# Scratch-slot choice for the last two squared-activation tiles between the output projection and the Winograd up projection

A Trainium2 kernel in Tile, reviewed for correctness before it was run.

## The reference

~~~python
import jax, jax.numpy as jnp
from jax import lax
import numpy as np
D_MODEL = 2048
BATCH = 1
SEQ = 512
DEPTH = 1
POOL_WINDOWS = (2, 4, 8, 16)
POOL_GROUPS = 4
POOL_GROUP_DIM = D_MODEL // 16
POOL_WIDTH = POOL_GROUPS * POOL_GROUP_DIM
GDN_HEAD_DIM = 128
GDN_HEADS = (3 * D_MODEL // 8) // GDN_HEAD_DIM
GDN_WIDTH = GDN_HEADS * GDN_HEAD_DIM
GDN_CONV = 4
GDN_CHUNK = 64
LRU_BLOCK_DIM = 128
LRU_WIDTH = D_MODEL - POOL_WIDTH - GDN_WIDTH
LRU_BLOCKS = LRU_WIDTH // LRU_BLOCK_DIM
LRU_CONV = 4
LRU_C = 8.0
IN_SIZES = (POOL_WIDTH, GDN_WIDTH, GDN_WIDTH, GDN_WIDTH, GDN_WIDTH, GDN_HEADS, GDN_HEADS, LRU_WIDTH, LRU_WIDTH)
IN_COLS = POOL_WIDTH + 4 * GDN_WIDTH + 2 * GDN_HEADS + 2 * LRU_WIDTH
D_FF = 3 * D_MODEL
FFN_CONV = 3
EPS = 1e-6
kernel_name = 'hymba_pool_gdn_rglru_convffn'
def rmsnorm(x, w):
    xf = x.astype(jnp.float32)
    y = xf * lax.rsqrt(jnp.mean(xf * xf, axis=-1, keepdims=True) + EPS)
    return (y * w.astype(jnp.float32)).astype(x.dtype)
def l2norm(t):
    return t * lax.rsqrt(jnp.sum(t * t, axis=-1, keepdims=True) + EPS)
def causal_dwconv(x, w):
    k = w.shape[0]
    return lax.conv_general_dilated(
        x, w[:, None, :].astype(x.dtype), window_strides=(1,), padding=[(k - 1, 0)],
        dimension_numbers=('NWC', 'WIO', 'NWC'), feature_group_count=x.shape[-1])
def split_points():
    return np.cumsum(np.array(IN_SIZES))[:-1].tolist()
def pool_mixer(u, w, b, scale):
    bsz, s, _ = u.shape
    uf = u.astype(jnp.float32).reshape(bsz, s, POOL_GROUPS, POOL_GROUP_DIM)
    cs = jnp.cumsum(uf, axis=1)
    pos = jnp.arange(s)
    outs = []
    for g, win in enumerate(POOL_WINDOWS):
        c = cs[:, :, g]
        lag = jnp.pad(c, ((0, 0), (win, 0), (0, 0)))[:, :s]
        cnt = jnp.minimum(pos + 1, win).astype(jnp.float32)[None, :, None]
        outs.append((c - lag) / cnt - uf[:, :, g])
    d = jnp.stack(outs, axis=2).astype(u.dtype)
    y = jnp.einsum('bsgc,gcd->bsgd', d, w) + b
    return y.reshape(bsz, s, POOL_WIDTH) * scale
def gated_deltanet(q, k, v, z, a, bt, conv_w, a_log, dt_bias, norm_w):
    bsz, s, _ = q.shape
    H, Dh, C = GDN_HEADS, GDN_HEAD_DIM, GDN_CHUNK
    N = s // C
    out_dtype = z.dtype
    qkv = jax.nn.silu(causal_dwconv(jnp.concatenate([q, k, v], axis=-1), conv_w)).astype(jnp.float32)
    q, k, v = jnp.split(qkv, 3, axis=-1)
    def heads(t):
        return t.reshape(bsz, N, C, H, Dh).transpose(0, 3, 1, 2, 4)
    def per_head(t):
        return t.reshape(bsz, N, C, H).transpose(0, 3, 1, 2)
    q = l2norm(heads(q)) * (Dh ** -0.5)
    k = l2norm(heads(k))
    v = heads(v)
    beta = jax.nn.sigmoid(per_head(bt.astype(jnp.float32)))
    g = -jnp.exp(a_log.astype(jnp.float32)) * jax.nn.softplus(a.astype(jnp.float32) + dt_bias.astype(jnp.float32))
    g = jnp.cumsum(per_head(g), axis=-1)
    causal = jnp.tril(jnp.ones((C, C), dtype=bool))
    strict = jnp.tril(jnp.ones((C, C), dtype=bool), -1)
    decay = jnp.exp(jnp.where(causal, g[..., :, None] - g[..., None, :], -jnp.inf))
    kk = jnp.einsum('bhncd,bhnsd->bhncs', k, k)
    m = jnp.where(strict, beta[..., None] * kk * decay, 0.0) + jnp.eye(C, dtype=jnp.float32)
    rhs = jnp.concatenate([k * (beta * jnp.exp(g))[..., None], v * beta[..., None]], axis=-1)
    wu = lax.linalg.triangular_solve(m, rhs, left_side=True, lower=True)
    w_c, u_c = wu[..., :Dh], wu[..., Dh:]
    attn = jnp.einsum('bhncd,bhnsd->bhncs', q, k) * decay
    g_last = g[..., -1]
    q_dec = q * jnp.exp(g)[..., None]
    k_dec = k * jnp.exp(g_last[..., None] - g)[..., None]
    def step(state, xs):
        qd, kd, wc, uc, at, gl = xs
        v_new = uc - jnp.einsum('bhcd,bhde->bhce', wc, state)
        o = jnp.einsum('bhcd,bhde->bhce', qd, state) + jnp.einsum('bhcs,bhse->bhce', at, v_new)
        state = state * jnp.exp(gl)[..., None, None] + jnp.einsum('bhcd,bhce->bhde', kd, v_new)
        return state, o
    xs = tuple(jnp.moveaxis(t, 2, 0) for t in (q_dec, k_dec, w_c, u_c, attn, g_last))
    s0 = jnp.zeros((bsz, H, Dh, Dh), jnp.float32)
    _, o = lax.scan(step, s0, xs)
    o = o.transpose(1, 0, 3, 2, 4).reshape(bsz, s, H, Dh)
    zf = z.astype(jnp.float32).reshape(bsz, s, H, Dh)
    o = o * lax.rsqrt(jnp.mean(o * o, axis=-1, keepdims=True) + EPS) * norm_w.astype(jnp.float32) * jax.nn.silu(zf)
    return o.reshape(bsz, s, GDN_WIDTH).astype(out_dtype)
def rglru_mixer(xb, gate, conv_w, conv_b, wa, ba, wx, bx, lam):
    bsz, s, _ = xb.shape
    xc = causal_dwconv(xb, conv_w) + conv_b
    xh = xc.reshape(bsz, s, LRU_BLOCKS, LRU_BLOCK_DIM)
    r = jax.nn.sigmoid((jnp.einsum('bshc,hcd->bshd', xh, wa).reshape(bsz, s, LRU_WIDTH) + ba).astype(jnp.float32))
    i = jax.nn.sigmoid((jnp.einsum('bshc,hcd->bshd', xh, wx).reshape(bsz, s, LRU_WIDTH) + bx).astype(jnp.float32))
    log_a = -LRU_C * r * jax.nn.softplus(-lam.astype(jnp.float32))
    a = jnp.exp(log_a)
    mult = jnp.sqrt(-jnp.expm1(2.0 * log_a))
    pos = jnp.arange(s)[None, :, None]
    mult = jnp.where(pos == 0, 1.0, mult)
    b_in = mult * i * xc.astype(jnp.float32)
    def combine(lhs, rhs):
        return (lhs[0] * rhs[0], rhs[0] * lhs[1] + rhs[1])
    _, h = lax.associative_scan(combine, (a, b_in), axis=1)
    y = h * jax.nn.gelu(gate.astype(jnp.float32))
    return y.astype(xb.dtype)
def conv_ffn(h, w_up, conv_w, w_down):
    up = h @ w_up
    gate, val = jnp.split(up, 2, axis=-1)
    gate = causal_dwconv(gate, conv_w)
    return (jax.nn.gelu(gate) * val) @ w_down
def setup_inputs(seed: int = 0) -> dict:
    key = jax.random.key(seed)
    ks = jax.random.split(key, 24)
    f32 = jnp.float32
    L = DEPTH
    nrm = lambda k, shape, sc: jax.random.normal(k, shape, f32) * sc
    gain = lambda k, shape: 1.0 + 0.02 * jax.random.normal(k, shape, f32)
    dt = jnp.exp(jax.random.uniform(ks[8], (L, GDN_HEADS), f32, np.log(1e-3), np.log(1e-1)))
    a0 = jax.random.uniform(ks[17], (L, LRU_WIDTH), f32, 0.9, 0.999) ** (1.0 / LRU_C)
    return {
        'x': nrm(ks[0], (BATCH, SEQ, D_MODEL), 1.0),
        'norm1_w': gain(ks[1], (L, D_MODEL)),
        'w_in': nrm(ks[2], (L, D_MODEL, IN_COLS), D_MODEL ** -0.5),
        'pool_w': nrm(ks[3], (L, POOL_GROUPS, POOL_GROUP_DIM, POOL_GROUP_DIM), POOL_GROUP_DIM ** -0.5),
        'pool_b': nrm(ks[4], (L, POOL_GROUPS, POOL_GROUP_DIM), 0.01),
        'pool_scale': 0.5 + 0.05 * jax.random.normal(ks[5], (L, POOL_WIDTH), f32),
        'gdn_conv_w': nrm(ks[6], (L, GDN_CONV, 3 * GDN_WIDTH), GDN_CONV ** -0.5),
        'gdn_a_log': jnp.log(jax.random.uniform(ks[7], (L, GDN_HEADS), f32, 1.0, 16.0)),
        'gdn_dt_bias': dt + jnp.log(-jnp.expm1(-dt)),
        'gdn_norm_w': gain(ks[9], (L, GDN_HEAD_DIM)),
        'lru_conv_w': nrm(ks[10], (L, LRU_CONV, LRU_WIDTH), LRU_CONV ** -0.5),
        'lru_conv_b': nrm(ks[11], (L, LRU_WIDTH), 0.01),
        'lru_wa': nrm(ks[12], (L, LRU_BLOCKS, LRU_BLOCK_DIM, LRU_BLOCK_DIM), LRU_BLOCK_DIM ** -0.5),
        'lru_ba': nrm(ks[13], (L, LRU_WIDTH), 0.01),
        'lru_wx': nrm(ks[14], (L, LRU_BLOCKS, LRU_BLOCK_DIM, LRU_BLOCK_DIM), LRU_BLOCK_DIM ** -0.5),
        'lru_bx': nrm(ks[15], (L, LRU_WIDTH), 0.01),
        'lru_lambda': jnp.log(a0 / (1.0 - a0)),
        'w_out': nrm(ks[16], (L, D_MODEL, D_MODEL), D_MODEL ** -0.5),
        'norm2_w': gain(ks[18], (L, D_MODEL)),
        'ffn_up': nrm(ks[19], (L, D_MODEL, 2 * D_FF), D_MODEL ** -0.5),
        'ffn_conv_w': nrm(ks[20], (L, FFN_CONV, D_FF), FFN_CONV ** -0.5),
        'ffn_down': nrm(ks[21], (L, D_FF, D_MODEL), D_FF ** -0.5),
        'final_norm_w': gain(ks[22], (D_MODEL,)),
    }
def reference(x, norm1_w, w_in, pool_w, pool_b, pool_scale, gdn_conv_w, gdn_a_log, gdn_dt_bias,
              gdn_norm_w, lru_conv_w, lru_conv_b, lru_wa, lru_ba, lru_wx, lru_bx, lru_lambda,
              w_out, norm2_w, ffn_up, ffn_conv_w, ffn_down, final_norm_w):
    cuts = split_points()
    for l in range(DEPTH):
        h = rmsnorm(x, norm1_w[l])
        proj = h @ w_in[l]
        u_pool, q, k, v, z, a, bt, xr, gr = jnp.split(proj, cuts, axis=-1)
        y_pool = pool_mixer(u_pool, pool_w[l], pool_b[l], pool_scale[l])
        y_gdn = gated_deltanet(q, k, v, z, a, bt, gdn_conv_w[l], gdn_a_log[l], gdn_dt_bias[l], gdn_norm_w[l])
        y_lru = rglru_mixer(xr, gr, lru_conv_w[l], lru_conv_b[l], lru_wa[l], lru_ba[l],
                            lru_wx[l], lru_bx[l], lru_lambda[l])
        mixed = jnp.concatenate([y_pool.astype(x.dtype), y_gdn.astype(x.dtype), y_lru.astype(x.dtype)], axis=-1)
        x = x + mixed @ w_out[l]
        x = x + conv_ffn(rmsnorm(x, norm2_w[l]), ffn_up[l], ffn_conv_w[l], ffn_down[l])
    return rmsnorm(x, final_norm_w)
_drawn_inputs = setup_inputs
def setup_inputs(seed=0):
    import zlib
    import numpy as np
    out = dict(_drawn_inputs(seed))
    spreads = {}
    factors = {'norm1_w': 3.662,
     'pool_b': 64.0,
     'gdn_norm_w': 6.837,
     'lru_conv_b': 2.936,
     'lru_ba': 64.0,
     'lru_bx': 64.0,
     'norm2_w': 11.508,
     'final_norm_w': 7.944,
     'pool_scale': 6.437}
    for name, (base, spread) in spreads.items():
        noise = np.random.default_rng([zlib.crc32(name.encode()), seed]).standard_normal(out[name].shape)
        drawn = base * np.exp(spread * noise) if base else spread * noise
        out[name] = __import__('jax').numpy.asarray(drawn.astype(out[name].dtype))
    for name, factor in factors.items():
        out[name] = (out[name] * factor).astype(out[name].dtype)
    return out
~~~

## The kernel before

This version deadlocked:

~~~text
DeadlockException: Deadlock detected!
Tile sq15_6465 (needed by I-6466, InstActivation from kernel.py::761) is waiting for a slot of tag 'acc14' of pool 'ffn' (bufs=1); all of that tag's slots are held by xp7_5334.
Tile rb2_6746 (needed by I-6747, InstDMACopy from kernel.py::977) is waiting for a slot of tag 'r1' of pool 'ffn' (bufs=2); all of that tag's slots are held by rb0_6253, rb1_6495.
If the tiles on a line above must be live at the same time, raise bufs= for their tag or give some of them another tag.
  line 1109, in kernel: with tile.TileContext(nc, schedule_with_timeline_sim=True) as tc:
~~~

Parts that the change does not touch are left out, as marked.

~~~python
from contextlib import ExitStack
import numpy as np
import concourse.bass as bass
import concourse.tile as tile
from concourse import mybir
F32 = mybir.dt.float32
F32R = mybir.dt.float32r
BF16 = mybir.dt.bfloat16
I32 = mybir.dt.int32
AF = mybir.ActivationFunctionType
ALU = mybir.AluOpType
AX = mybir.AxisListType
PSUM = bass.MemoryType.PSUM
DRAM = bass.MemoryType.DRAM
P = 128
S = 512
D = 2048
KT = D // P
NC = S // P
H = 6
NB = 6
NG = 4
WINS = (2, 4, 8, 16)
NFF = 48
EPS = 1e-6
NT = 11
NW = 4
_W = [("gcw", 72), ("lcw", 24), ("lcb", 6), ("lba", 6), ("lbx", 6), ("lam", 6), ("pb", 4), ("psc", 4),
      ("gnw", 1), ("fcw", 144), ("n2", 16), ("nf", 16)]
COL = {}
# ... lines 31 to 34 left out
NPRM = _o
U0, Q0, K0, V0, Z0, A0, XR0, GR0 = 0, 512, 1280, 2048, 2816, 3584, 3596, 4364
COL0 = {"u": U0, "q": Q0, "k": K0, "v": V0, "z": Z0, "xr": XR0, "gr": GR0}
ORDER = []
# ... lines 39 to 42 left out
UNITS = [(_k, _i, COL0[_k] + P * _i) for _k, _i in ORDER]
NU = len(UNITS)
KORDER = [0, 1, 2, 3] + [10 + i for i in range(6)] + [4 + i for i in range(6)]
HT, HK = S // 2, KT // 2
BLOCKS, SUMS = ["a11", "a12", "a22"], ["s3", "s1", "s2", "s4"]
DORD = [d + 8 * i for d in range(8) for i in range(2)]
G = 2
T_R, T_S, T_T = 0.216, 0.218, 0.109
INV_WAIT = 22.0
DOWN_GAP = 1.2
ND = 4
NWARM = 14
Y1, Y2, Y3 = 2.2, 2.8, 2.2
MANUAL = {mybir.EngineType.PE, mybir.EngineType.SP}
def bc(ap, n):
    return ap.unsqueeze(2).broadcast_to([ap.shape[0], ap.shape[1], n])
class Body:
# ... lines 60 to 90 left out
    def rsqrt(self, out, a, tag, n, iters=3):
        nc = self.nc
        y = self.sm.tile([P, n], F32, tag=f"rs_y{n}", name=f"{tag}_y", bufs=3)
        t = self.sm.tile([P, n], F32, tag=f"rs_t{n}", name=f"{tag}_t", bufs=3)
# ... lines 95 to 101 left out
    def softplus(self, pool, out, x, n, tag, sign=1.0):
        nc = self.nc
        ab = pool.tile([P, n], F32, tag=f"{tag}a", name=f"{tag}_abs")
        u = pool.tile([P, n], F32, tag=f"{tag}u", name=f"{tag}_u")
        s = pool.tile([P, n], F32, tag=f"{tag}s", name=f"{tag}_s")
        z = pool.tile([P, n], F32, tag=f"{tag}z", name=f"{tag}_z")
# ... lines 108 to 121 left out
    def token_rstd(self, ssum, pool, tag, out):
        nc = self.nc
        n = ssum.shape[1] // P
        pt = self.aux.tile([P, S], F32, tag="aux", name=f"ps_{tag}")
# ... lines 126 to 128 left out
        ms = pool.tile([P, n], F32, tag=f"ms{n}", name=f"ms_{tag}")
        nc.vector.tensor_scalar(ms, pt[:, 0:n], 1.0 / D, EPS, op0=ALU.mult, op1=ALU.add)
        rt = pool.tile([P, n], F32, tag=f"rt{n}", name=f"rt_{tag}")
        self.rsqrt(rt, ms, tag, n)
        yield 3.5
        ps = self.aux.tile([P, S], F32, tag="aux", name=f"{tag}_ps")
# ... lines 135 to 138 left out
    def prep(self, src, name, pre="w"):
        nc = self.nc
        raw = self.wp.tile([P, 1024], F32, tag="raw", name=f"raw_{name}", bufs=3)
        nc.sync.dma_start(out=raw, in_=src)
        pool, n = (self.wp, NW) if pre == "w" else (self.wd, ND)
        hi = pool.tile([P, 1024], F32R, tag=pre + "hi", name=f"hi_{name}", bufs=n)
        lo = pool.tile([P, 1024], F32R, tag=pre + "lo", name=f"lo_{name}", bufs=n)
# ... lines 146 to 168 left out
    def square_into(self, ssum, x, pool, d, tag, bufs, eng):
# ... lines 170 to 173 left out
        sq = pool.tile([P, ssum.shape[1]], F32, tag=tag, name=f"sq{d}", bufs=bufs)
        nc.scalar.activation(sq, x, AF.Square)
        eng.tensor_tensor(out=ssum, in0=ssum, in1=sq, op=ALU.add)
    def split(self, x, n, name, scale=None):
        nc = self.nc
        h = self.ap_.tile([P, S], F32R, tag=f"ah{n}", name=f"{name}h{n}")
        l = self.ap_.tile([P, S], F32R, tag=f"al{n}", name=f"{name}l{n}")
# ... lines 181 to 188 left out
    def run(self):
        tc, nc, io = self.tc, self.nc, self.io
        with ExitStack() as ctx:
            pool = lambda name, **k: ctx.enter_context(tc.tile_pool(name=name, **k))
# ... lines 193 to 200 left out
            self.prmt = cp.tile([P, NPRM], F32, name="prmt")
            cst = cp.tile([P, 4, P], F32, name="cst")
# ... lines 203 to 206 left out
    def psum(self, name):
        return self.mm.tile([P, S], F32, tag="mm", name=name)
    def auxt(self, name):
        return self.aux.tile([P, NC, P], F32, tag="aux", name=name)
    def tmp(self, name, shape=None, dt=F32):
        return self.tp.tile(shape or [P, S], dt, tag="t", name=name, bufs=NT)
# ... lines 213 to 215 left out
    def in_phase(self):
        tc, nc, io = self.tc, self.nc, self.io
        with ExitStack() as ctx:
            pool = lambda name, **k: ctx.enter_context(tc.tile_pool(name=name, **k))
# ... lines 220 to 230 left out
            wab2 = [self.gp.tile([P, 8, P], F32R, tag=("LT", "T")[i], name=f"wab2_{i}", bufs=1) for i in range(2)]
# ... lines 232 to 236 left out
            n1 = g1.tile([P, KT], F32, name="n1")
# ... lines 238 to 281 left out
            self.rstd = g1.tile([P, S], F32, name="rstd1b")
            self.rcnt = g1.tile([P, NG, 16], F32, name="rcnt")
# ... lines 284 to 289 left out
            for n in range(2, NU):
# ... lines 291 to 294 left out
                else:
                    out_w[n + 2 - NU] = [self.prep_half(io["w_out"][DORD[n + 2 - NU]], 0, f"o{n + 2 - NU}")]
                self.start(n, ps)
                if n == NU - 3:
                    for b in range(NB):
                        self.ensure(lambda: 10 + b in self.y)
                        t = self.gp.tile([P, S], F32, tag=("kbT", "qT")[b % 2], name=f"yr{b}", bufs=(4, 3)[b % 2])
                        nc.sync.dma_start(out=t, in_=self.y[10 + b])
                        self.y[10 + b] = t
            for d in range(2):
                out_w[d].append(self.prep_half(io["w_out"][DORD[d]], 1, f"o{d}"))
            self.ah, self.al = [], []
            def take(kt):
# ... lines 308 to 317 left out
            assert not self.cos
            self.out_w = [None, None] + [self.prep_unit(io["w_out"][DORD[d]], f"o{d}") for d in (2, 3)]
    def start(self, n, ps):
        kind, i, _ = UNITS[n]
# ... lines 322 to 349 left out
    def gdn_gates(self, ssum, psab):
        nc, g1, io = self.nc, self.g1, self.io
        n = NC * H
        sel = g1.tile([P, 12], F32, name="sel")
        nc.sync.dma_start(out=sel, in_=io["sel"])
        hb = g1.tile([P, 2, H], F32, name="hb")
# ... lines 356 to 361 left out
        pst = self.aux.tile([P, S], F32, tag="aux", name="ps_ab")
# ... lines 363 to 368 left out
        t3 = lambda nm: g1.tile([P, NC, H], F32, name=nm)
        f2 = lambda t: t.rearrange("p c h -> p (c h)")
        beta, g, x, ea = t3("beta"), t3("g"), t3("gx"), g1.tile([P, 1, H], F32, name="ea")
# ... lines 372 to 378 left out
        psg = self.aux.tile([P, S], F32, tag="aux", name="ps_g")
# ... lines 380 to 382 left out
        G = g1.tile([P, 2, NC, H], F32, name="G")
        nc.vector.tensor_copy(G.rearrange("p a c h -> p (a c h)"), psg[:, 0:2 * n])
        eG = g1.tile([P, 2, NC, H], F32, name="eG")
# ... lines 386 to 396 left out
    def gdn_front(self, kind, h, ps):
# ... lines 398 to 407 left out
        else:
            yield from self.wait(lambda: has(h - 2, "at") if kind == "k" else has(h - 3, "o"))
            t = gp.tile([P, S], F32, tag=f"{kind}T", name=f"{kind}T{h}", bufs=3 if kind == "q" else 2)
# ... lines 411 to 417 left out
        if kind == "v":
            bv = gp.tile([P, NC, P], F32, tag="bv", name=f"bv{h}", bufs=2)
# ... lines 420 to 423 left out
        ss = gp.tile([P, NC], F32, tag=f"ss_{kind}", name=f"ss_{kind}{h}", bufs=2)
# ... lines 425 to 427 left out
        r = gp.tile([P, NC], F32, tag=f"r_{kind}", name=f"r_{kind}{h}", bufs=4)
        self.rsqrt(r, ss, f"r_{kind}{h}", NC)
        if kind == "q":
# ... lines 431 to 436 left out
            at = gp.tile([P, NC, P], F32, tag="at", name=f"at{h}", bufs=2)
# ... lines 438 to 440 left out
        br = gp.tile([P, NC], F32, tag="br", name=f"br{h}", bufs=2)
# ... lines 442 to 444 left out
        dr = gp.tile([P, NC], F32, tag="dr", name=f"dr{h}", bufs=2)
        nc.vector.tensor_tensor(out=dr, in0=r, in1=self.eD[:, :, h], op=ALU.mult)
        kd = gp.tile([P, NC - 1, P], F32, tag="kd", name=f"kd{h}", bufs=4)
# ... lines 448 to 452 left out
        ft = gp.tile([P, NC, P], F32, tag="ft", name=f"ft{h}", bufs=2)
# ... lines 454 to 462 left out
        kbT = gp.tile([P, NC, P], F32, tag="kbT", name=f"kbT{h}", bufs=4)
# ... lines 464 to 467 left out
        if "LT" not in pr:
            pr["LT"] = gp.tile([P, 2 * NC, P], F32, tag="LT", name=f"LT{h // 2}", bufs=1)
# ... lines 470 to 474 left out
    def gdn_pair(self, p):
# ... lines 476 to 478 left out
        LT = self.pr[p]["LT"]
        d1 = self.dr.tile([4, 2 * NC, 32, 32], F32, tag="d1", name=f"d1_{p}", bufs=2)
# ... lines 481 to 483 left out
        ll = gp.tile([32, 32, 32], F32, tag="T", name=f"ll{p}", bufs=1)
        nc.gpsimd.dma_start(out=ll.rearrange("p s c -> p (s c)"), in_=d1.rearrange("b n s c -> (b n) (s c)"))
        tl = gp.tile([32, 32, 32], F32, tag="tl", name=f"tl{p}", bufs=1)
        nc.gpsimd.memset(tl, 0.0)
        nc.gpsimd.memset(tl.rearrange("p s c -> p (s c)")[:, 0:1024:33], 1.0)
        tm = gp.tile([32, 256], F32, tag="tm", name=f"tm{p}", bufs=1)
# ... lines 490 to 497 left out
        d2 = self.dr.tile([4, 2 * NC, 32, 32], F32, tag="d2", name=f"d2_{p}", bufs=2)
        nc.gpsimd.dma_start(out=d2.rearrange("b n s c -> (b n) (s c)"), in_=tl.rearrange("p s c -> p (s c)"))
        T = gp.tile([P, 2 * NC, P], F32, tag="T", name=f"T{p}", bufs=1)
# ... lines 501 to 506 left out
        TT = gp.tile([P, 2 * NC, P], F32, tag="TT", name=f"TT{p}", bufs=1)
# ... lines 508 to 513 left out
    def tri_inverse(self, h, LT, T, TT):
        nc = self.nc
        for lev in (32, 64):
# ... lines 517 to 519 left out
            X = self.tmp(f"X{h}_{lev}", [P, NC, P])
# ... lines 521 to 535 left out
    def gdn_scan(self, h):
# ... lines 537 to 541 left out
        mo = gp.tile([P, NC], F32, tag="mo", name=f"mo{h}", bufs=2)
        sq = self.tmp(f"sqo{h}", [P, NC, P])
        st = None
        small = lambda tag, nm: self.tp.tile([P, P], F32, tag=tag, name=nm, bufs=3 if tag == "st" else 2)
# ... lines 546 to 582 left out
        t = gp.tile([P, NC], F32, tag="mo2", name=f"mo2{h}", bufs=2)
# ... lines 584 to 586 left out
        fac = gp.tile([P, NC], F32, tag="fac", name=f"fac{h}", bufs=2)
# ... lines 588 to 594 left out
        yt = self.yp.tile([P, S], F32, name=f"y_gdn{h}")
# ... lines 596 to 605 left out
    def lru_consts(self):
        nc, g1 = self.nc, self.g1
        n = NB
        sp = g1.tile([P, n], F32, name="lsp")
        self.softplus(g1, sp, self.prmt[:, COL["lam"]:COL["lam"] + n], n, "spl", sign=-1.0)
        self.sc, self.nsc = g1.tile([P, n], F32, name="lsc"), g1.tile([P, n], F32, name="lnsc")
        nc.vector.tensor_scalar(self.sc, sp, -8.0, None, op0=ALU.mult)
        nc.vector.tensor_scalar(self.nsc, sp, 8.0, None, op0=ALU.mult)
    def lru_front(self, b, ps):
# ... lines 615 to 619 left out
        self.conv(x1, xc, "lcw", b, 4, bias=self.prm("lcb", b))
        w2 = self.tmp(f"w2_{b}", [P, 2, 2 * P], F32R)
        self.parts(wl.rearrange("p a c -> p (a c)"), w2[:, 0, :], w2[:, 1, :])
        xh, xl = self.tmp(f"xch{b}", dt=F32R), self.tmp(f"xcl{b}", dt=F32R)
        self.parts(xc, xh, xl)
        yield 12.0
        gates = []
        for gi, bn in enumerate(("lba", "lbx")):
            pg = self.aux.tile([P, S], F32, tag="aux", name=f"ps_l{b}_{gi}")
            self.mm3(pg, w2[:, 0, :], w2[:, 1, :], slice(gi * P, gi * P + P), xh, xl, True, True)
            self.now += 3 * T_R
            t = self.tmp(f"lg{b}_{gi}")
            nc.scalar.activation(t, pg, AF.Sigmoid, bias=self.prm(bn, b))
            gates.append(t)
        r, i = gates
        nc.gpsimd.tensor_tensor(out=i, in0=i, in1=xc, op=ALU.mult)
        a = self.tmp(f"la{b}")
        nc.scalar.activation(a, r, AF.Exp, scale=self.sc[:, b:b + 1])
        nc.scalar.activation(r, r, AF.Tanh, scale=self.nsc[:, b:b + 1])
        a2 = self.tmp(f"la2{b}")
        nc.gpsimd.tensor_tensor(out=a2, in0=a, in1=a, op=ALU.mult)
        nc.vector.scalar_tensor_tensor(out=a2, in0=a2, scalar=1.0, in1=r, op0=ALU.add, op1=ALU.mult)
        nc.scalar.activation(a2, a2, AF.Sqrt)
        nc.vector.memset(a2[:, 0:1], 1.0)
        nc.vector.tensor_tensor(out=i, in0=i, in1=a2, op=ALU.mult)
        hh = self.tmp(f"lh{b}")
        nc.vector.tensor_tensor_scan(out=hh, data0=a, data1=i, initial=0.0, op0=ALU.mult, op1=ALU.add)
        self.lh[b] = hh
    def lru_gate(self, b, ps):
        nc = self.nc
        x1 = self.evac(ps, f"gr{b}")
        nc.scalar.activation(x1, x1, AF.Gelu_apprx_tanh)
        yield from self.wait(lambda: b in self.lh)
        yl = self.tmp(f"yl{b}")
        nc.vector.tensor_tensor(out=yl, in0=self.lh[b], in1=x1, op=ALU.mult)
        y = self.dr.tile([P, S], F32, name=f"y_lru{b}")
        nc.gpsimd.dma_start(out=y, in_=yl)
        self.y[10 + b] = y
    def pool_mixer(self, g, ps):
        nc = self.nc
        win = WINS[g]
        wp = self.tmp(f"wp{g}", [P, P])
        nc.sync.dma_start(out=wp, in_=self.io["w_pool"][:, g, :])
        u = self.evac(ps, f"u{g}")
        s, k = u, 1
        while k < win:
            s2 = self.tmp(f"pl{g}_{k}")
            nc.scalar.copy(out=s2[:, :k], in_=s[:, :k])
            nc.vector.tensor_tensor(out=s2[:, k:], in0=s[:, k:], in1=s[:, :S - k], op=ALU.add)
            s, k = s2, 2 * k
        d = self.tmp(f"pd{g}")
        nc.vector.scalar_tensor_tensor(out=d, in0=s, scalar=1.0 / win, in1=u, op0=ALU.mult, op1=ALU.subtract)
        nc.vector.tensor_tensor(out=d[:, :win], in0=s[:, :win], in1=self.rcnt[:, g, :win], op=ALU.mult)
        nc.vector.tensor_tensor(out=d[:, :win], in0=d[:, :win], in1=u[:, :win], op=ALU.subtract)
        w2 = self.tmp(f"wp2_{g}", [P, 2, P], F32R)
        self.parts(wp, w2[:, 0, :], w2[:, 1, :])
        dh, dl = self.tmp(f"pdh{g}", dt=F32R), self.tmp(f"pdl{g}", dt=F32R)
        self.parts(d, dh, dl)
        yield 9.0
        pp = self.aux.tile([P, S], F32, tag="aux", name=f"ps_p{g}")
        self.mm3(pp, w2[:, 0, :], w2[:, 1, :], slice(0, P), dh, dl, True, True)
        self.now += 3 * T_R
        y = self.gp.tile([P, S], F32, tag=("kT", "ft")[g % 2], name=f"y_pool{g}", bufs=2)
        nc.vector.tensor_scalar(y, pp, self.prm("pb", g), self.prm("psc", g), op0=ALU.add, op1=ALU.mult)
        self.y[g] = y
    def out_phase(self):
        tc, nc, io = self.tc, self.nc, self.io
        with ExitStack() as ctx:
            pool = lambda name, **k: ctx.enter_context(tc.tile_pool(name=name, **k))
            g2 = pool("g2", bufs=1)
            ep = self.ep = pool("ffn", bufs=1)
            def acc_tiles(src, nm):
                acc, acc2 = [], []
                for d in range(0, KT, 2):
                    t = ep.tile([P, 2, S], F32, tag=f"acc{d}", name=f"{nm}{d}")
                    nc.sync.dma_start(out=t, in_=src(d))
                    acc2.append(t)
                    acc += [t[:, 0, :], t[:, 1, :]]
                return acc, acc2
            xp = []
            for p in range(HK):
                t = ep.tile([P, 2, S], F32, tag=f"acc{2 * p}", name=f"xp{p}")
                nc.sync.dma_start(out=t, in_=io["xT"].rearrange("q (i k) s -> q k i s", i=2)[:, p])
                xp.append(t)
            acc = lambda d: xp[d % HK][:, d // HK, :]
            x1d = self.dr.tile([P, KT, S], F32, name="x1d")
            ssum = g2.tile([P, S], F32, tag="ssum", name="ssum2")
            rstd = g2.tile([P, S], F32, tag="rstd", name="rstd2")
            self.forms = {f: [None] * HK for f in BLOCKS + SUMS}
            free = [f"{t}{n}" for n in range(KT) for t in ("ah", "al")]
            tt = nc.vector.tensor_tensor
            st = {}
            def act_tile(name, shape):
                return self.ap_.tile(shape, F32R, tag=free.pop(0), name=name)
            def sums(p):
                big = p == HK - 1
                xs = ep.tile([P, 2, S], F32, tag="acc12" if big else "r3", name=f"xs{p}")
                for i in range(2):
                    nc.scalar.activation(xs[:, i, :], acc(p + 8 * i), AF.Copy, scale=self.prm("n2", p + 8 * i))
                t = st[p] = ep.tile([P, 4, HT], F32, tag="acc8" if big else "r1", name=f"st{p}", bufs=1 if big else 2)
                a11, a21, a12, a22 = xs[:, 0, 0:HT], xs[:, 0, HT:S], xs[:, 1, 0:HT], xs[:, 1, HT:S]
                tt(out=t[:, 1, :], in0=a21, in1=a22, op=ALU.subtract)
                tt(out=t[:, 2, :], in0=t[:, 1, :], in1=a11, op=ALU.subtract)
                tt(out=t[:, 3, :], in0=t[:, 2, :], in1=a12, op=ALU.add)
                tt(out=t[:, 0, :], in0=a11, in1=a21, op=ALU.subtract)
            def split_sums(p):
                t = st.pop(p)
                if p < HK - 2:
                    fh, fl = (ep.tile([P, 4, HT], F32R, tag=f"ea{2 * p + i}", name=f"fs{i}_{p}") for i in range(2))
                    nc.scalar.copy(out=fh, in_=t)
                    tt(out=fl, in0=t, in1=fh.bitcast(F32), op=ALU.subtract)
                    for i, f in enumerate(SUMS):
                        self.forms[f][p] = fh[:, i, :], fl[:, i, :]
                    return
                for n in range(2):
                    fh, fl = (act_tile(f"fs{i}_{p}_{n}", [P, 2, HT]) for i in range(2))
                    nc.scalar.copy(out=fh, in_=t[:, 2 * n:2 * n + 2, :])
                    tt(out=fl, in0=t[:, 2 * n:2 * n + 2, :], in1=fh.bitcast(F32), op=ALU.subtract)
                    for i in range(2):
                        self.forms[SUMS[2 * n + i]][p] = fh[:, i, :], fl[:, i, :]
            def split_block(x, h, l, d):
                nc.scalar.activation(h, x, AF.Copy, scale=self.prm("n2", d))
                nc.vector.scalar_tensor_tensor(out=l, in0=x, scalar=self.prm("n2", d), in1=h.bitcast(F32),
                                               op0=ALU.mult, op1=ALU.subtract)
            def first_block(p):
                t = act_tile(f"fa_{p}", [P, 2, HT])
                split_block(acc(p)[:, 0:HT], t[:, 0, :], t[:, 1, :], p)
                self.forms["a11"][p] = t[:, 0, :], t[:, 1, :]
            def second_blocks(p):
                h, l = (act_tile(f"fb{i}_{p}", [P, S]) for i in range(2))
                split_block(acc(p + 8), h, l, p + 8)
                self.forms["a12"][p] = h[:, 0:HT], l[:, 0:HT]
                self.forms["a22"][p] = h[:, HT:S], l[:, HT:S]
            def out_done(d, ps):
                tt(out=acc(d), in0=acc(d), in1=ps, op=ALU.add)
                nc.gpsimd.dma_start(out=x1d[:, d, :], in_=acc(d))
            def squares(d, eng, tag="r1", bufs=2):
                if d == 0:
                    nc.scalar.activation(ssum, acc(d), AF.Square)
                    return
                sq = ep.tile([P, S], F32, tag=tag, name=f"sq{d}", bufs=bufs)
                nc.scalar.activation(sq, acc(d), AF.Square)
                eng.tensor_tensor(out=ssum, in0=ssum, in1=sq, op=ALU.add)
            def finished(n, ps):
                d = DORD[n]
                out_done(d, ps)
                squares(d, nc.gpsimd)
                if d >= HK:
                    sums(d - HK)
                    if d - HK < HK - 2:
                        split_sums(d - HK)
            def norm2():
                yield 5.0
                yield from self.token_rstd(ssum, g2, "n2", rstd)
            for n in range(2):
                finished(n, self.first_out[n])
            wts = self.out_w
            wts += [[], []] * 7
            half = lambda n, i: wts[n].append(self.prep_half(io["w_out"][DORD[n]], i, f"o{n}"))
            for n in range(2, KT - 2):
                ps = self.psum(f"ps_o{n}")
                self.gemm([(ps, wts[n])], self.ah, self.al)
                if n + 2 < KT - 2:
                    half(n + 2, 0)
                    half(n + 2, 1)
                elif n + 2 == KT - 2:
                    half(KT - 2, 0)
                    half(KT - 1, 0)
                else:
                    half(KT - 2, 1)
                    half(KT - 1, 1)
                if n < KT - 3:
                    finished(n, ps)
            up = UpProjection(self, ep, rstd)
            ctx.enter_context(tc.manual_schedule(engines={mybir.EngineType.DVE, mybir.EngineType.Activation,
                                                          mybir.EngineType.Pool}))
            def during(kt):
                if kt == 0:
                    finished(KT - 3, ps)
                elif kt == 2:
                    split_sums(HK - 2)
                elif kt == 3:
                    up.load(up.LEAD)
                p = {4: 0, 5: 1, 7: 2, 8: 3, 10: 4, 11: 5, 13: 6}.get(kt)
                if p is not None:
                    first_block(p)
                    second_blocks(p)
                if kt in (9, 12):
                    up.split(1 if kt == 9 else 2)
            last = [self.psum(f"ps_o{n}") for n in (KT - 2, KT - 1)]
            self.gemm([(last[i], wts[KT - 2 + i]) for i in range(2)], self.ah, self.al, before=during)
            for i in range(2):
                out_done(DORD[KT - 2 + i], last[i])
            first_block(HK - 1)
            up.split(3)
            sums(HK - 1)
            split_sums(HK - 1)
            second_blocks(HK - 1)
            def last_squares():
                for i in range(2):
                    squares(DORD[KT - 2 + i], nc.vector, ("acc10", "acc14")[i], 1)
                self.spawn(norm2())
            up.todo[1] = [last_squares]
            gd = up.run()
            self.ensure(lambda: not self.cos)
            gh, gl = {}, {}
            def load_g(j):
                q = j // G % 2
                raw = ep.tile([P, S], F32, tag=f"ea{2 + j % 2}", name=f"graw{j}")
                nc.sync.dma_start(out=raw, in_=gd[j])
                t = ep.tile([P, 2, S], F32R, tag=("r1", f"ea{j % 2}")[q], name=f"gs{j}", bufs=(2, 1)[q])
                nc.scalar.copy(out=t[:, 0, :], in_=raw)
                nc.vector.tensor_tensor(out=t[:, 1, :], in0=raw, in1=t[:, 0, :].bitcast(F32), op=ALU.subtract)
                gh[j], gl[j] = t[:, 0, :], t[:, 1, :]
            def down_weights(j0, i):
                return [self.prep(io["w_down"][j][:, 1024 * i:1024 * i + 1024], f"d{j}_{i}")
                        for j in range(j0, j0 + G)]
            for j in range(G):
                load_g(j)
            wd = down_weights(0, 0)
            acc, acc2 = acc_tiles(lambda d: x1d[:, d:d + 2, :], "accd")
            for j0 in range(0, NFF - G, G):
                for d in range(KT):
                    if d == 0:
                        nxt = down_weights(j0, 1)
                        for j in range(j0 + G, j0 + 2 * G):
                            load_g(j)
                    if d == 8:
                        wd = nxt
                        nxt = down_weights(j0 + G, 0)
                    ps = self.aux.tile([P, S], F32, tag="aux", name=f"ps_d{j0}_{d}")
                    wsl = slice((d % 8) * P, (d % 8) * P + P)
                    for i in range(G):
                        hi, lo = wd[i]
                        self.mm3(ps, hi, lo, wsl, gh[j0 + i], gl[j0 + i], i == 0, i == G - 1)
                    self.step(3 * G * T_R)
                    nc.vector.tensor_tensor(out=acc[d], in0=acc[d], in1=ps, op=ALU.add)
                wd = nxt
            j0 = NFF - G
            wl = [wd, down_weights(j0, 1)]
            HS = S // 2
            NP, ND_ = (2, 6), 10
            s3 = g2.tile([P, 2, HS], F32, tag="ssum", name="ssum3")
            r3 = g2.tile([P, 2, HS], F32, tag="rstd", name="rstd3")
            pts, norm_row = {}, {}
            AFTER = 9
            def sums(t, parts, last=False):
                first = t not in pts
                if first:
                    pts[t] = self.mm.tile([P, S], F32, tag="mm", name=f"ps_n3_{t}")
                for i, q in enumerate(parts):
                    for c in range(HS // P):
                        nc.tensor.matmul(pts[t][:, c:c + 1], q[:, c * P:(c + 1) * P], self.ones[:, 0:1],
                                         start=first and i == 0 and c == 0, stop=last and i == len(parts) - 1,
                                         skip_group_check=True)
                        self.now += 0.21
            def finish(t, late):
                sl = slice(t * HS, (t + 1) * HS)
                for d in range(ND_, KT):
                    nc.scalar.activation(acc[d][:, sl], acc[d][:, sl], AF.Copy, scale=self.prm("nf", d))
                yield 4.0 if t == 0 else 0.5
                n = HS // P
                sums(t, late[-2:] + [s3[:, t, :]], last=True)
                pt = pts[t]
                ms = g2.tile([P, n], F32, tag=f"ms{n}", name=f"ms3_{t}", bufs=2)
                nc.vector.tensor_scalar(ms, pt[:, 0:n], 1.0 / D, EPS, op0=ALU.mult, op1=ALU.add)
                rt = g2.tile([P, n], F32, tag=f"rt{n}", name=f"rt3_{t}", bufs=2)
                self.rsqrt(rt, ms, f"n3_{t}", n)
                yield 3.0
                ps = self.aux.tile([P, S], F32, tag="aux", name=f"n3_ps{t}")
                for c in range(n):
                    self.mm_s(ps[:, c * P:(c + 1) * P], rt[:, c:c + 1].broadcast_to([P, P]), self.ident)
                nc.scalar.copy(out=r3[:, t, :], in_=ps[:, 0:HS])
                norm_row[t] = ps
            def scale(t, e):
                sl = slice(t * HS, (t + 1) * HS)
                a = acc[e][:, sl]
                if e < ND_:
                    nc.vector.scalar_tensor_tensor(out=a, in0=a, scalar=self.prm("nf", e), in1=norm_row[t][:, 0:HS],
                                                   op0=ALU.mult, op1=ALU.mult)
                else:
                    nc.gpsimd.tensor_tensor(out=a, in0=a, in1=r3[:, t, :], op=ALU.mult)
                if e % 2:
                    nc.sync.dma_start(out=io["outT"][:, e - 1:e + 1, sl], in_=acc2[e // 2][:, :, sl])
            for t in range(2):
                sl = slice(t * HS, (t + 1) * HS)
                late, ps8, n8 = [], {}, 8 if t == 0 else 0
                def part(d, i):
                    hi, lo = wl[d // 8][i]
                    wsl = slice((d % 8) * P, (d % 8) * P + P)
                    self.mm3(ps8[d][:, :HS], hi, lo, wsl, gh[j0 + i][:, sl], gl[j0 + i][:, sl], i == 0, i == G - 1)
                    self.step(3 * T_R * HS / S)
                def parts(ds):
                    for d in ds:
                        pl, tag = (self.mm, "mm") if d % 2 else (self.aux, "aux")
                        ps8[d] = pl.tile([P, S], F32, tag=tag, name=f"ps_e{t}_{d}")
                        part(d, 0)
                    for d in ds:
                        for i in range(1, G):
                            part(d, i)
                        a = acc[d][:, sl]
                        nc.vector.tensor_tensor(out=a, in0=a, in1=ps8[d][:, :HS], op=ALU.add)
                        q = self.ap_.tile([P, HS], F32, tag=("ah", "al")[t] + str(d), name=f"sq3_{t}_{d}")
                        if d == 0:
                            nc.scalar.activation(s3[:, t, :], a, AF.Square)
                            continue
                        nc.scalar.activation(q, a, AF.Square)
                        if d < KT - NP[t]:
                            nc.gpsimd.tensor_tensor(out=s3[:, t, :], in0=s3[:, t, :], in1=q, op=ALU.add)
                        else:
                            late.append(q)
                            if len(late) > 2:
                                sums(t, late[-3:-2])
                        if t == 1 and d > AFTER:
                            self.ensure(lambda: 0 in norm_row)
                            scale(0, d - AFTER - 1)
                            if d - AFTER - 1 + ND_ < KT:
                                scale(0, d - AFTER - 1 + ND_)
                if n8:
                    parts(range(n8))
                for d in range(n8, KT):
                    parts([d])
                if t == 1:
                    for e in range(KT - AFTER - 1, ND_):
                        scale(0, e)
                self.spawn(finish(t, late))
            self.ensure(lambda: not self.cos)
            for e in (0, 1, 10, 2, 3, 11, 4, 5, 12, 6, 7, 13, 8, 9, 14, 15):
                scale(1, e)
class UpProjection:
    SLOT = {"b11": 0, "t1": 3, "b22": 4, "b21": 5, "t2": 6, "t3": 8, "t4": 9}
    ACT_FORM = {"b22": "s4", "b11": "a11", "t3": "s3", "t1": "s1", "t2": "s2", "b21": "a12", "t4": "a22"}
    CHAIN = {"b11": ("ra", (0, 0)), "t1": ("ra", (1, 0)), "t2": ("ra", (1, 1)), "t4": ("ra", (0, 1)),
             "b22": ("rb", (1, 1)), "t3": ("rb", (1, 0)), "b21": ("rc", (0, 1))}
    NEXT = {"b11": "t1", "t1": "t2", "t2": "t4", "b22": "t3"}
    TAG = {"ra": ("raw", 3), "rb": ("r1", 2), "rc": ("r3", 1)}
    BANK = {"b22": "z", "t1": "z", "b11": "x", "b21": "x", "t2": "y", "t3": "y", "t4": "y"}
    LAG, LEAD = 3, 7
    def __init__(self, body, ep, rstd):
        self.b, self.nc, self.ep, self.rstd = body, body.nc, ep, rstd
        self.slots = sorted(((1 if (j, f) == (1, "b11") else 7 * j + o, j, f)
                             for j in range(NFF) for f, o in self.SLOT.items()))
        self.raw, self.parts, self.bank, self.st = {}, {}, {}, {}
        self.todo, self.gd = {}, {}
        self.n_load = self.n_split = 0
    def block(self, j, f):
        g, i = self.CHAIN[f][1]
        return self.b.io["w_up"][j, g][:, 8 * i:8 * i + 8, :].rearrange("p k c -> p (k c)")
    def load(self, n):
        while self.n_load < min(n, len(self.slots)):
            _, j, f = self.slots[self.n_load]
            self.n_load += 1
            if f in ("b22", "b11", "b21"):
                r = self.CHAIN[f][0]
                tag, bufs = self.TAG[r]
                pool = self.b.wp if tag == "raw" else self.ep
                t = pool.tile([P, 1024], F32, tag=tag, name=f"{r}{j}", bufs=bufs)
                self.nc.sync.dma_start(out=t, in_=self.block(j, f))
                self.raw[j, r] = t
    def split(self, n):
        nc, wp = self.nc, self.b.wp
        while self.n_split < min(n, len(self.slots)):
            _, j, f = self.slots[self.n_split]
            self.n_split += 1
            raw = self.raw[j, self.CHAIN[f][0]]
            hi = wp.tile([P, 1024], F32R, tag="whi", name=f"hi_{f}_{j}", bufs=NW)
            lo = wp.tile([P, 1024], F32R, tag="wlo", name=f"lo_{f}_{j}", bufs=NW)
            nc.scalar.copy(out=hi, in_=raw)
            nc.vector.tensor_tensor(out=lo, in0=raw, in1=hi.bitcast(F32), op=ALU.subtract)
            self.parts[j, f] = hi, lo
            if f in self.NEXT:
                nc.gpsimd.dma_start(out=raw, in_=self.block(j, self.NEXT[f]), accum_op=ALU.add)
    def product(self, j, f):
        nc, b = self.nc, self.b
        k = self.BANK[f]
        first = (j, k) not in self.bank
        if first:
            pool, tag = (b.aux, "aux") if k == "z" else (b.mm, "mm")
            self.bank[j, k] = pool.tile([P, S], F32, tag=tag, name=f"ps_{k}{j}")
        ps = self.bank[j, k][:, 0:HT]
        hi, lo = self.parts.pop((j, f))
        for kt in range(HK):
            sl = slice(kt * P, kt * P + P)
            ta, tb = b.forms[self.ACT_FORM[f]][kt]
            st, en = first and kt == 0, kt == HK - 1
            mm = lambda w, x, s, e: nc.tensor.matmul(ps, w[:, sl], x, start=s, stop=e, skip_group_check=True)
            mm(hi, ta, st, False)
            mm(hi, tb, False, False)
            mm(lo, ta, False, en)
        b.step(8 * 0.36)
    def stage(self, j, f):
        nc, ep, b = self.nc, self.ep, self.b
        x, y, z = (self.bank.get((j, k)) for k in "xyz")
        ps = lambda t: t[:, 0:HT]
        tt = nc.vector.tensor_tensor
        at = lambda d, fn: self.todo.setdefault(self.now + d, []).append(fn)
        if f == "b11":
            e = ep.tile([P, 4, HT], F32, tag=f"acc{2 * (j % 2)}", name=f"e{j}")
            self.st[j] = {"p1": e[:, 0, :], "z1": e[:, 1, :], "v": e[:, 2, :], "u3": e[:, 3, :]}
            nc.scalar.copy(out=e[:, 0, :], in_=ps(x))
            return
# ... lines 1021 to 1023 left out
        elif f == "b21":
            s["gv"] = ep.tile([P, 2, S], F32, tag=f"acc{4 + 2 * (j % 2)}", name=f"gv{j}")
# ... lines 1026 to 1034 left out
        elif f == "t4":
            gv = s["gv"]
            tt(out=gv[:, 0, HT:S], in0=s["p1"], in1=ps(y), op=ALU.add)
            h = ep.tile([P, 2, S], F32, tag=f"acc{8 + 2 * (j % 2)}", name=f"h{j}")
# ... lines 1039 to 1043 left out
            def mul():
                tt(out=gv[:, 1, :], in0=gv[:, 1, :], in1=h[:, 1, :], op=ALU.mult)
                self.gd[j] = b.dr.tile([P, S], F32, name=f"g{j}")
# ... lines 1047 to 1099 left out
def kernel(**inputs):
# ... lines 1101 to 1104 left out
    for name, v in _layout(inputs).items():
        arrays[f"in_{name}"] = v
        io[name] = nc.dram_tensor(f"in_{name}", v.shape, mybir.dt.from_np(v.dtype), kind="ExternalInput").ap()
    io["outT"] = nc.dram_tensor("outT", (P, KT, S), F32, kind="ExternalOutput").ap()
# ... lines 1109 to 1114 left out
~~~

## The change

The sums of squares for the second RMS norm cover sixteen feature tiles. The last two (features 7 and 15) are deferred into the first steps of the up projection, so that the block forms the matmuls need are produced first. Their two scratch tiles borrow residual-accumulator slots that are idle at that moment, because the `r1` slots already hold prefetched up-projection weights. The edit takes the second scratch tile from `acc6` so that both squares can be formed and `norm2` can start.

~~~diff
--- before.py
+++ after.py
@@ -816,9 +816,9 @@
             split_sums(HK - 1)
             second_blocks(HK - 1)
             def last_squares():
                 for i in range(2):
-                    squares(DORD[KT - 2 + i], nc.vector, ("acc10", "acc14")[i], 1)
+                    squares(DORD[KT - 2 + i], nc.vector, ("acc10", "acc6")[i], 1)
                 self.spawn(norm2())
             up.todo[1] = [last_squares]
             gd = up.run()
             self.ensure(lambda: not self.cos)
~~~

## The check

The check is the build for the chip, then a run in the instruction-level simulator with its race detector on. The run must end, and the outputs must be finite and agree with the reference within bounds. The ways it can end:

A. it passes
B. a data race: two accesses to the same memory (SBUF, PSUM or DRAM) that nothing orders, a PSUM bank conflict among them
C. a semaphore race: a wait that different increments can meet, or an increment or clear that is not ordered with a wait and can change what the wait sees
D. deadlock or hang: instructions wait on each other for ever, whether the build finds the cycle, the simulator stops, or the run times out
E. NaN or inf turns up in an output or on the way
F. wrong values: finite, but they differ from the reference by more than the check allows
G. a read of memory that was never written or still holds another tile's data, or an access out of bounds
H. the build refuses the kernel: no space, an operand or instruction that the hardware rules do not allow, or a check of the builder such as low-precision accumulation
I. the chip stops the program with an error

## The review, before the run

**What the change must cure.** `DORD[14]` is 7 and `DORD[15]` is 15. `acc(7)` and `acc(15)` are both views of `xp[7]`, whose tag is `acc14` with one slot. The old code asked for `acc14` for `sq15` while the Square that fills it reads `xp7`. That tile could never release its slot, so the wait was on itself.

**New slot `acc6`, earlier holder.** `xp3` holds it. Its accesses are:
- the load;
- `out_done(3)` and `out_done(11)` with their `x1d` DMAs;
- both squares and `sums(3)`;
- `first_block(3)` and `second_blocks(3)`, run at `kt == 8` by the table `{4: 0, 5: 1, 7: 2, 8: 3, ...}`.

All of these are emitted before `up.run()`, and `last_squares` sits in `up.todo[1]`. ACT, DVE and Pool follow program order by then, so nothing that frees `xp3` lies behind `sq15`.

**New slot `acc6`, later holder.** `gv{j}` uses `acc{4 + 2 * (j % 2)}`, so `gv1` is the next visible user. It is created at stage `b21` of j=1, at slot 7+5=12. `sq15` dies at the DVE add into `ssum` around slot 1.

**`acc10` for `sq7`.** `xp5` is finished at `kt == 11`, and the next visible user is `h1`, at t4 of j=1 (slot 16). The report does not list `sq7`, which fits its having already obtained this slot.

**Second line of the report (`rb2` on `r1`).** This needs care, because it could be an independent cycle.
- In sorted order, b22 of j=0 has index 3, t3 of j=0 has index 6, b22 of j=1 has index 9 and b22 of j=2 has index 16.
- If the hidden loop runs seven ahead on loads and three ahead on splits, as `LAG, LEAD = 3, 7` suggests, `rb2` loads near product 9. The last read of `rb0`, the t3 split, is issued near product 4.
- So `rb0` is released well before `rb2` in program order. It stayed held only because ACT had stopped at `sq15`, so the line is a consequence.

**Other tags near the edit.**
- `st7` takes `acc8` after `xp4` is done (`kt == 10`), and `xs7` takes `acc12` after `xp6` (`kt == 13`). Both precede `last_squares`.
- `r3`: `xs6` ends at `kt == 0`, and `rc0` loads at `kt == 3`. Safe.
- The `free` list holds 32 tags. Use is 21 for p=0..6, 4 for `split_sums(6)` and 7 for p=7, which makes 32. Each is popped after its `ah`/`al` operand has been consumed.
- `xp7` now releases `acc14` after the two Squares and the `x1d` DMAs. The next visible user is `accd14`.

**Data order.** `ssum` is updated in place, on Pool through d=14 and on DVE for the last two. Tile orders this read-after-write on the same tile. `norm2` is spawned after both squares are emitted, so its matmuls read the complete sum. The late-bound names `acc` and `sums` are rebound only after `up.run()` returns.

**Shapes and space.** `sq15` is [P, 512] fp32, 2 KiB, in a slot sized for [P, 2, 512], 4 KiB. The pool already has the tag with `bufs=1`, so SBUF use does not grow. The dtype and the value written are unchanged.

**PSUM.** No bank changes. `norm2` takes its `aux` tiles at the same program points as before.

**Numerics.** The arithmetic is identical, because only an address moves.

**Least trust.** The up-projection stages and `run()` are partly hidden, and the scheduler never got past `sq15` in this version. A hidden use of an `acc` tag, or of `rstd` before `norm2` has written it, would appear only now. `norm2` waits 5.0 and then 3.5 against steps of 2.88, so it ends near product 5. The full `gv` is not assembled until t4 at slot 9, so the margin looks adequate.

Chances: A 0.80, B 0.02, C 0.01, D 0.09, E 0.01, F 0.03, G 0.02, H 0.02, I 0.00.

Forecast: A.

## The result

The version gave wrong values.

~~~text
output 0 (1, 512, 2048): relative error 1.263e+00 (under 2e-2 is asked for); farthest at (0, 301, 502): -28.911867141723633 for 21.132671356201172
~~~

## The repair

A later version passed the same check. Against the failing version:

~~~diff
--- before.py
+++ after.py
@@ -768,19 +768,19 @@
                     sums(d - HK)
                     if d - HK < HK - 2:
                         split_sums(d - HK)
             def norm2():
                 yield 5.0
                 yield from self.token_rstd(ssum, g2, "n2", rstd)
             for n in range(2):
                 finished(n, self.first_out[n])
             wts = self.out_w
-            wts += [[], []] * 7
+            wts += [[] for _ in range(KT - len(wts))]
             half = lambda n, i: wts[n].append(self.prep_half(io["w_out"][DORD[n]], i, f"o{n}"))
             for n in range(2, KT - 2):
                 ps = self.psum(f"ps_o{n}")
                 self.gemm([(ps, wts[n])], self.ah, self.al)
                 if n + 2 < KT - 2:
                     half(n + 2, 0)
                     half(n + 2, 1)
                 elif n + 2 == KT - 2:
                     half(KT - 2, 0)
~~~

## Why

**The fault.** The line is `wts += [[], []] * 7` in `out_phase`. Python's list repetition copies references. The fourteen new entries are therefore two list objects, each appearing seven times.

`self.out_w` is built as `[None, None]` plus two units, so it has length 4 and the new entries are indices 4 to 17. Indices 4, 6, 8, 10, 12 and 14 are one list. Indices 5, 7, 9, 11, 13 and 15 are the other. The writer is `half = lambda n, i: wts[n].append(...)`, so every append for an even n lands in one list and every append for an odd n in the other.

**Trip by trip, for even n:**
- At n=2, `half(4, 0)` and `half(4, 1)` make the even list [o4 half 0, o4 half 1].
- At n=4, `self.gemm([(ps, wts[n])], ...)` sees exactly those two entries, which is right. Afterwards o6's halves are appended as entries 2 and 3.
- At n=6, `wts[6]` is the same list. Its first two entries are still o4's halves, and o6's own are third and fourth.
- By the final gemm the even list holds 12 entries. o14's halves are the last two.

The odd list behaves the same way, starting from o5.

The body of `gemm` is in left-out lines. If it takes entries 0 and 1 for the two halves of the contraction, n=6, 8, 10, 12 and 14 multiply by o4's weights, and n=7 to 15 odd by o5's. By `DORD`, that gives feature tiles 3 to 7 the projection through `w_out[2]`, and tiles 11 to 15 the projection through `w_out[10]`. Ten of sixteen residual tiles are then wrong. The second norm and the feed-forward block carry the error to every output.

**The message.** A relative error of 1.263e+00 fits an error of that extent. The farthest element, feature 502, falls in tile 3 if features are laid out 128 to a tile. That is n=6, the first affected trip. This agrees with the account but does not prove it, because `_layout` and the lines that unpack `outT` are left out, and on this account the error reaches every output.

**Why nothing else complained.** The reads are of live tiles that were written, with the right shape and dtype, and Tile orders them. The race and memory checks have nothing to object to in that; here it was the comparison of values that did. No deadlock need follow either: on this reading the later gemms wait on no tile of o6 or after, so the tensor engine can go on.

**The change under review.** Moving the second square from `acc14` to `acc6` removed the deadlock, since this version ran to the end. It did not bring in the wrong values. The `wts` line stands outside its hunk and was already in the version that deadlocked, which never produced a number.

**The repair.** The only changed line is `wts += [[] for _ in range(KT - len(wts))]`. The comprehension makes a new list on each step, so each n owns its two halves. That cures the fault. The new length, 4 + 12 = 16 instead of 18, has no part in the cure, because no index above 15 is used. As this line is the whole difference and the repaired version passed, the cause is settled.

**Not settled.** Which entries `gemm` picks from an overlong list is not shown. No run compares the residual after the output projection tile by tile.

## On a chip

Yes: the aliasing is resolved while the kernel is being built, so the matmuls themselves name the wrong weight tiles, and a chip executing them would give wrong numbers, with nothing in this fault to raise an error. This rests on the code; no run on a chip is shown.

## The review in hindsight

The review missed the fault and gave F 0.03. The step that went wrong is the use made of "The arithmetic is identical, because only an address moves." As a comparison of the new version with the old one, that sentence is right. It then serves as evidence that the values are right, which assumes the old version computed the right values. The old version had stopped in the build and had never yielded an output.

The checking followed the tags near the edit (`acc*`, `r1`, `r3`, `free`). It never followed the weights of the output projection, which pass through the same `out_phase`. The "Least trust" paragraph did note that the scheduler had never got past `sq15`, but it looked for trouble in the hidden up projection.

The visible lines were enough to raise the alarm: `wts += [[], []] * 7` next to `wts[n].append`. Writing out `wts[6]` after n=4 gives four entries, two of them belonging to o4.

The slot analysis held. The deadlock went away, and the `rb2` line did go with it, as the review said.

## What to carry to other kernels

When a change clears a deadlock that the build reported, the values of that version have never been tested, so the rest of the kernel needs reading for wrong results and not only the edited line. Check every Python container that holds tiles for shared references: `[[], []] * 7` followed by `append` puts the tiles of many trips in one list. Write the list out for two or three trips and see which tile each matmul would take. Reading the wrong live tile need not raise a race, a slot error or an unwritten-memory error. Here none was raised, and the comparison with the reference showed the fault.
